# A change to a kernel

A Trainium2 kernel in raw Bass. Each change is traced through the code before it is run; then its result is given, and at the end why.

## The inputs

From the reference program:

~~~python
D_MODEL = 1024
BATCH = 1
SEQ = 512
DEPTH = 2
HEAD_DIM = 64
ROPE_THETA = 10000.0
EPS = 1e-6
NEG_INF = -1e30
Q_BLOCK = 128
MLA_HEADS = 8
MLA_Q_RANK = 256
MLA_KV_RANK = 128
MLA_NOPE_DIM = 64
MLA_ROPE_DIM = 32
MLA_V_DIM = 64
DIL_PATTERNS = ((128, 1), (512, 4), (2048, 16))
DIL_HEADS_PER_GROUP = 4
DIL_HEADS = DIL_HEADS_PER_GROUP * len(DIL_PATTERNS)
BAND_BLOCK = 128
NA_HEADS = 8
NA_KH = 8
NA_KW = 16
GRID_W = 64
N_BRANCH = 3
D_FF = -(-(8 * D_MODEL) // (3 * 256)) * 256
A_COLS = MLA_Q_RANK + MLA_KV_RANK + MLA_ROPE_DIM
B_COLS = 3 * DIL_HEADS * HEAD_DIM
C_COLS = 3 * NA_HEADS * HEAD_DIM
G_COLS = N_BRANCH * D_MODEL
IN_COLS = A_COLS + B_COLS + C_COLS + G_COLS
IN_SPLITS = (MLA_Q_RANK, MLA_Q_RANK + MLA_KV_RANK, A_COLS, A_COLS + B_COLS, A_COLS + B_COLS + C_COLS)
A_OUT = MLA_HEADS * MLA_V_DIM
B_OUT = DIL_HEADS_PER_GROUP * HEAD_DIM
C_OUT = NA_HEADS * HEAD_DIM
ATTN_W = D_MODEL // 2
N_Q_HEADS = ATTN_W // HEAD_DIM
N_KV_HEADS = N_Q_HEADS // 4
def setup_inputs(seed=0):
    out = dict(first_inputs(seed))
    for name, value in second_inputs(seed + 1).items():
        if name != "x":
            out[name + "_2"] = value
    return out
def setup_inputs(seed=0):
    import zlib
    import numpy as np
    out = dict(_drawn_inputs(seed))
    spreads = {}
    factors = {'g_mix': 8.0,
     'g_q': 8.0,
     'g_kv': 8.0,
     'rpb': 4.804,
     'g_ffn': 5.306,
     'g_final': 5.468,
     'b_ada_2': 8.0,
     'q_gain_2': 8.0,
     'k_gain_2': 8.0,
     'ln_b_2': 3.899}
    for name, (base, spread) in spreads.items():
        noise = np.random.default_rng([zlib.crc32(name.encode()), seed]).standard_normal(out[name].shape)
        drawn = base * np.exp(spread * noise) if base else spread * noise
        out[name] = __import__('jax').numpy.asarray(drawn.astype(out[name].dtype))
    for name, factor in factors.items():
        out[name] = (out[name] * factor).astype(out[name].dtype)
    return out
~~~

## The kernel

This version passes the check below. Parts that the changes do not touch are left out, as marked.

~~~python
from contextlib import ExitStack, contextmanager
import numpy as np
import concourse.bass as bass
from concourse import mybir
F32 = mybir.dt.float32
F32R = mybir.dt.float32r
ALU = mybir.AluOpType
ACT = mybir.ActivationFunctionType
AX_X = mybir.AxisListType.X
P = 128
T = 512
D = 1024
DC = D // P
DEPTH = 2
NQB = T // P
HALF_T = T // 2 + 2
HD = 64
EPS = 1e-6
LN_EPS = 1e-5
NEG = -1e30
THETA = 10000.0
GRID = 64
ROWS = T // GRID
UNIT = DC * P
# ... lines 25 to 45 left out
B_Q, B_K, B_KREST = 0, 12, (16, 10, 17, 11)
ALPHA = (2 * DEPTH) ** 0.25
IN2_UNITS = 22
ADA_UNITS = 24
N_V1 = 19
# ... lines 51 to 57 stand in the diff
    def next(self, n=1):
        self.k += n
        return self.base + self.k
    def now(self):
        return self.base + self.k
@contextmanager
def repeat(eng, times, counts):
    with eng.Fori(0, times) as i:
        before = [(c.base, c.k) for c, _ in counts]
        for c, per in counts:
            c.base, c.k = i * per + (c.base + c.k), 0
        yield i
        for c, per in counts:
            assert c.k == per, (counts.index((c, per)), c.k, per)
    for (c, per), (base, k) in zip(counts, before):
        c.base, c.k = base, k + per * times
def build(nc, d):
    ctx = ExitStack()
    with ctx:
# ... lines 77 to 84 left out
        def own(name, shape, dt=F32):
            return at(name, shape, room(4 * int(np.prod(shape[1:]))), dt)
# ... lines 87 to 95 left out
        s32 = at("s32", [P, DC, T], scr)
# ... lines 97 to 117 left out
        lnsq = at("lnsq", [P, DC, T], hd)
# ... lines 119 to 138 left out
        tmp = [pt[:].rearrange("p a b -> p (a b)")[:, i * T:(i + 1) * T] for i in range(3)]
# ... lines 140 to 147 left out
        cst = own("cst", [P, 2 * P + 4])
        ident, perm16 = cst[:, 0:P], cst[:, P:2 * P]
        ones, headsel = cst[:, 2 * P:2 * P + 1], cst[:, 2 * P + 2:2 * P + 4]
        v1_all = own("v1_all", [P, DEPTH + 1, N_V1])
        v1 = own("v1", [P, N_V1])
        gnext = own("gnext", [P, DC])
# ... lines 154 to 163 stand in the diff
        rs = own("rs", [P, 40])
        nt = own("nt", [P, 40])
        negmax = own("negmax", [P, 4])
# ... lines 167 to 172 stand in the diff
        def sem(name):
            return ctx.enter_context(nc.semaphore(name))
        landed = [sem(f"landed{s}") for s in range(2)]
        hi_made = sem("hi_made")
# ... lines 177 to 179 left out
        unit_done = [sem(f"unit_done{s}") for s in range(2)]
        bank_free = [sem(f"bank_free{b}") for b in range(2)]
        ada_step = sem("ada_step")
        ada_used = [sem(f"ada_used{s}") for s in range(2)]
# ... lines 184 to 189 stand in the diff
        std_ready = sem("std_ready")
        rs_ready = sem("rs_ready")
        rsb_done = sem("rsb_done")
        hn_ready = sem("hn_ready")
        hhi_ready = sem("hhi_ready")
        h_ready = sem("h_ready")
# ... lines 196 to 200 left out
        ln_ready = sem("ln_ready")
# ... lines 202 to 225 left out
        y_ready = sem("y_ready")
# ... lines 227 to 234 left out
        mod_ready = sem("mod_ready")
# ... lines 236 to 251 left out
        rope_in, in_rope = sem("rope_in"), sem("in_rope")
# ... lines 253 to 258 left out
        def c_order(b, dst, src):
            return (dst.rearrange("p f (r c) -> p f c r", r=ROWS)[:, :, 16 * b:16 * b + 16, :],
                    src.rearrange("p f (c r) -> p f c r", r=ROWS))
        K_PAIRS = A_HEADS // 2
        KV_STEPS = K_PAIRS + NQB
        UNITS_1 = (77, 76)
        X_COLS = 2 * NQB + len(C_VSTART)
# ... lines 266 to 271 stand in the diff
            split_n = [Count(), Count()]
            ud_n, ada_n = [Count(1), Count(1)], [Count(), Count()]
            ln_n, kv_n, rope_n = Count(), Count(), Count()
            def load(s, src, cols=UNIT, wait=True):
                if wait:
                    sp.wait_ge(split[s], split_n[s].next())
                to = raw[:, s, :]
                if cols < UNIT:
                    to = to.rearrange("p (h c) -> p h c", h=2)[:, :, 0:cols // 2]
                    src = src.rearrange("p (h c) -> p h c", h=2)
                sp.dma_start(to, src).then_inc(landed[s], 16)
            def load_ada(s, src):
                sp.wait_ge(ada_used[s], ada_n[s].next())
                sp.dma_start(raw[:, s, :], src).then_inc(landed[s], 16)
            for t, name in ((v1_all, "v1"), (cst, "cst")):
                sp.dma_start(t[:], d[name]).then_inc(in_cst, 16)
            for i, sm in enumerate(in_x):
                r = slice(2 * i, 2 * i + 2)
                sp.dma_start(x[:, r], d["xT"][:, r]).then_inc(sm, 16)
            sp.dma_start(rope[:], d["rope_b"]).then_inc(in_rope, 16)
            with repeat(sp, DEPTH, [(split_n[0], UNITS_1[0]), (split_n[1], UNITS_1[1]), (rope_n, 3),
# ... lines 293 to 331 left out
                for part, n in enumerate(FF_PARTS):
                    with repeat(sp, n, [(split_n[0], 1), (split_n[1], 1)]) as j:
                        for s in range(2):
                            load(s, d["w13"][lay, j + 8 * part, s])
                    with repeat(sp, DC // 2, [(split_n[0], 1), (split_n[1], 1)]) as j:
                        for s in range(2):
                            load(s, d["w2_%d" % part][lay, 2 * j + s], n * P)
            sp.wait_ge(in_rope, 16 * (DEPTH + 1))
            sp.dma_start(rope[:], d["rope_2"]).then_inc(rope_in, 16)
# ... lines 341 to 350 stand in the diff
                        load(s, d["w_in2"][lay, 2 * j + (2 + s)])
                for s in range(2):
                    load(s, d["w_out"][lay, s])
                for s in range(2):
                    sp.wait_ge(unit_done[s], ud_n[s].next(11))
                sp.dma_start(dft[:], d["dft"]).then_inc(dft_in, 16)
# ... lines 357 to 361 left out
            for c in range(0, DC, 2):
                sp.wait_ge(ln_ready, ln_n.next(2))
                sp.dma_start(d["out"][:, c:c + 2], x[:, c:c + 2]).then_inc(out_done, 16)
            sp.wait_ge(out_done, 16 * (DC // 2))
        @block.gpsimd
        def _(pool):
            land_n, hi_n = [Count(), Count()], Count()
            done_n = [Count(), Count()]
            step_n, sq_n, ln_n, s_n = Count(), Count(), Count(), Count()
# ... lines 371 to 381 left out
            def ada(thirds):
                for third in thirds:
                    acc = ada_acc[:, third, :]
# ... lines 385 to 396 left out
            def pair_sums(src, ready, count):
                for c in range(0, DC - 2, 2):
                    pool.wait_ge(ready, count.next(2))
                    pool.tensor_tensor(lnsq[:, c], src[:, c], src[:, c + 1], ALU.add).then_inc(pair_ready, 1)
                count.next(2)
            def pairs(n, cols=UNIT):
                with repeat(pool, n, [(land_n[0], 16), (land_n[1], 16), (done_n[0], 1), (done_n[1], 1), (hi_n, 4)]):
                    for s in range(2):
                        cut(s, cols)
            pool.wait_ge(dve_step, 1)
            with repeat(pool, DEPTH, [(land_n[0], (UNITS_1[0] + 12) * 16), (land_n[1], (UNITS_1[1] + 12) * 16),
# ... lines 408 to 421 left out
                with repeat(pool, DC // 2, [(land_n[0], 80), (land_n[1], 80), (done_n[0], 5), (done_n[1], 5),
                                            (hi_n, 20)]):
                    for e in range(2):
                        for k in range(5):
                            cut((5 * e + k) % 2, UNIT if k < 4 else 2 * P)
                pairs(DC // 2)
# ... lines 428 to 443 stand in the diff
            free_n = [Count(), Count()]
            ada_n = [Count(), Count()]
            sum_n, rs_n, h_n, pair_n, col_n, gl_n = Count(), Count(), Count(), Count(), Count(), Count()
            fin_n, c_n, cs_n, tr_n, nope_n = Count(), Count(), Count(), Count(), Count()
            p_n, pt_n, on_n, y_n, nm_n, mod_n = Count(), Count(), Count(), Count(), Count(), Count()
            pr_n, mg_n, kv_n, bs_n, kz_n, rb_n = Count(), Count(), Count(), Count(), Count(), Count()
            qn_n, qs_n, chu_n, dft_n, fou_n, y2_n, ex_n = Count(), Count(), Count(), Count(), Count(), Count(), Count()
            def tiles(bank, s, n, moving, rest, m=P, half=None, each=None):
                out = ps[bank][0:m, :]
                per = n // 2 if half is None else n
                for c in range(n):
                    part, k = (c // per, c % per) if half is None else (half, c)
                    w = slice(part * HALF + k * m, part * HALF + (k + 1) * m)
                    if each:
                        pe.wait_ge(*each(c))
                    if k == 0:
                        pe.wait_ge((half_split, split)[part][s], split_n[s].now())
# ... lines 461 to 466 left out
            def unit(s, n, moving, rest, m=P, each=None):
                pe.wait_ge(bank_free[s], free_n[s].next())
                split_n[s].next()
                tiles(s, s, n, moving, rest, m, each=each).then_inc(unit_done[s], 1)
            def pairs(times, n, moving, rest, each=None):
                if each:
                    unit(0, n, moving, rest, each=each)
                    unit(1, n, moving, rest)
                with repeat(pe, times - 1 if each else times,
                            [(split_n[0], 1), (split_n[1], 1), (free_n[0], 1), (free_n[1], 1)]):
                    for s in range(2):
                        unit(s, n, moving, rest)
# ... lines 479 to 493 stand in the diff
                                            vals[:, col + blk:col + blk + 1].to_broadcast([P, P]), ident,
                                            start=True, stop=True)
                return last
            def square_sums():
                return token_sums([s32[:, 0]], waits=[(sum_ready, sum_n.next())])
            def spread_rs(bank=7):
                pe.wait_ge(rs_ready, rs_n.next())
                spread(rs, 0, bank).then_inc(rsb_done, 1)
# ... lines 502 to 554 left out
            with repeat(pe, DEPTH, [(split_n[0], UNITS_1[0]), (split_n[1], UNITS_1[1]), (free_n[0], 55), (free_n[1], 55),
# ... lines 556 to 763 left out
                pe.wait_ge(gl_ready, gl_n.now() + 3)
                pairs(DC // 2, DC, mg[:, 0:DC], mg[:, DC:2 * DC], each=chunk_by_chunk(mg_ready, mg_n, DC))
                h_n.next(DC)
                for part, n in enumerate(FF_PARTS):
                    if part == 0:
                        unit(0, DC, h_hi, h_lo, each=chunk_by_chunk(h_ready, h_n, DC))
                        square_sums().then_inc(nsum_done, 1)
                        unit(1, DC, h_hi, h_lo)
                        spread_rs()
                        rb_n.next()
# ... lines 774 to 803 stand in the diff
                    for blk in range(NQB):
                        last = nc.tensor.matmul(ps[6][:, 10 * blk + 2 * t:10 * blk + 2 * t + 2],
                                                sqt[:, t, blk * P:(blk + 1) * P], headsel, start=True, stop=True)
                    return last
                free_0 = [free_n[s].now() + 1 for s in range(2)]
# ... lines 809 to 813 left out
                head_sums(4).then_inc(nsum_done, 1)
                pe.wait_ge(bank_free[1], free_0[1] + 3)
# ... lines 816 to 820 left out
                pe.wait_ge(rs_ready, rs_n.next())
                def q_spread(t):
                    for blk in range(NQB):
                        for e in range(2):
                            col = 10 * blk + 2 * t + e
# ... lines 826 to 848 left out
                def last_gate():
                    unit(1, DC, h_hi, h_lo)
                    pe.wait_ge(rope_in, 32)
                    for i in range(8):
                        t, blk = i // 4, i % 4
# ... lines 854 to 857 left out
                def gates_read():
                    pe.wait_ge(ch_used, chu_n.next(2))
                    for b in range(2):
                        pe.wait_ge(bank_free[b], free_n[b].now() + 1)
# ... lines 862 to 868 left out
                pe.wait_ge(dft_in, dft_n.next(16))
# ... lines 870 to 875 left out
                pe.wait_ge(in_fmix, ex_n.next(16))
                for t in range(2):
                    pe.wait_ge(fou_ready, fou_n.next())
                    nc.tensor.matmul(ps[2 + t][:], fmix[:, t, :], fou[:, t, :],
# ... lines 880 to 889 stand in the diff
            free_n = [Count(1), Count(1)]
            var_n, hn_n, fin_n, sum_n, gl_n, ff_n = Count(), Count(), Count(), Count(), Count(3), Count()
            proj_n, c_n = Count(), Count()
            nm_n, t_n, yt_n = Count(), Count(), Count()
            m_n, kv_n = Count(), Count()
            ch_n, tok_n, y2_n, mod_n, yg_n = Count(), Count(), Count(), Count(), Count()
            def copy_out(s, dst, src, scale=1.0, func=ACT.Copy, m=P):
                act.wait_ge(unit_done[s], ud_n[s].next())
                nc.scalar.activation(dst, src, func, scale=scale).then_inc(bank_free[s], 1)
            def root(cols, first=0):
                act.wait_ge(var_ready, var_n.next())
                nc.scalar.activation(std[:, first:first + cols], var[:, first:first + cols], ACT.Sqrt).then_inc(std_ready, 1)
            def gained(c, gain):
                nc.scalar.activation(h[:, c, :], x[:, c, :], ACT.Copy, scale=gain[:, c:c + 1]).then_inc(hhi_ready, 1)
                nc.scalar.activation(s32[:, c, :], x[:, c, :], ACT.Square).then_inc(sq_ready, 1)
            def next_input(gain):
                for c in range(DC):
                    act.wait_ge(bank_free[c % 2], free_n[c % 2].next())
                    gained(c, gain)
            def attention(n_heads, cols, src, move_pt, y_out, ring, gated=False, between=None):
                n = NQB * n_heads
                ahead = max(2, len(ring) - 1)
                chunks = cols // P
# ... lines 913 to 947 left out
            with repeat(act, DEPTH, [(ud_n[0], UNITS_1[0]), (ud_n[1], UNITS_1[1]), (free_n[0], 55), (free_n[1], 55), (var_n, 3),
# ... lines 949 to 1008 left out
                for i, bank in ((2, 3), (3, 4), (6, 7), (7, 1)):
                    act.wait_ge(proj_done, proj_n.now() + i + 1)
                    pair = i % 2 + i // 4 * 2
# ... lines 1012 to 1014 left out
                for pair in range(K_PAIRS):
                    bank = (0, 2, 3, 4)[pair]
# ... lines 1017 to 1055 left out
                for part, n in enumerate(FF_PARTS):
                    with repeat(act, n, [(ud_n[0], 1), (ud_n[1], 1), (free_n[0], 1), (free_n[1], 1), (ff_n, 1)]) as j:
                        ud_n[0].next()
                        ud_n[1].next()
                        act.wait_ge(bank_free[0], free_n[0].next())
                        nc.scalar.activation(prob[:, 0, 0:T], tmp[1], ACT.Silu).then_inc(silu_ready, 1)
                        free_n[1].next()
                        act.wait_ge(ff_ready, ff_n.next())
                        nc.scalar.activation(y[:, bass.ds(j, 1), :].rearrange("p a t -> p (a t)"), tmp[0],
                                             ACT.Copy).then_inc(mhi_ready, 1)
                    for s in range(2):
                        ud_n[s].next(DC // 2)
# ... lines 1068 to 1091 stand in the diff
                        nc.scalar.activation(qk2[:, bass.ds(2 * j + s, 1), :].rearrange("p a t -> p (a t)"), ps[s][:], ACT.Copy)
                        nc.scalar.activation(sqt[:, bass.ds(2 * j + s, 1), :].rearrange("p a t -> p (a t)"), ps[s][:],
                                             ACT.Square).then_inc(bank_free[s], 1)
                act.wait_ge(unit_done[0], ud_n[0].next())
                nc.scalar.activation(qk2[:, 4, :], ps[0][:], ACT.Copy)
                nc.scalar.activation(sqt[:, 4, :], ps[0][:], ACT.Square).then_inc(bank_free[0], 1)
# ... lines 1098 to 1104 left out
                def lead(t):
                    act.wait_ge(fin_done, fin_n.next() + 2)
# ... lines 1107 to 1124 left out
                def last_gate():
                    gate(7)
                    for i in range(8):
                        t, blk = i // 4, i % 4
                        act.wait_ge(ch_done, ch_n.next())
# ... lines 1130 to 1136 left out
                for t in range(2):
                    act.wait_ge(tok_done, tok_n.next())
                    nc.scalar.activation(odd[:, t, :], ps[4 + t][:, 0:HALF_T], ACT.Copy).then_inc(odd_ready, 1)
                for t in range(2, 4):
# ... lines 1141 to 1150 stand in the diff
            ud_n = [Count(1), Count(1)]
            free_n = [Count(1), Count(1)]
            nsum_n, std_n, rsb_n, hhi_n, rb_n = Count(), Count(), Count(), Count(), Count()
            post_n, proj_n, ch_n = Count(), Count(), Count()
            s_n, t_n, o_n, yt_n, yhi_n, bias_n = Count(), Count(), Count(), Count(), Count(), Count()
            adone_n, sq_n, pair_n, ln_n = Count(), Count(), Count(), Count()
            sig_n, mhi_n, mg_n, pr_n, ir_n, si_n = Count(), Count(), Count(), Count(3), Count(), Count()
            swap_n, turned_n = [Count(), Count()], Count()
            qb_n, odd_n, mix_n, y2hi_n, qhi_n, bl_n = Count(), Count(), Count(), Count(), Count(), Count()
            def step(instruction):
                instruction.then_inc(dve_step, 1)
                dve.wait_ge(dve_step, st_n.next())
            def roots(cols, first=0, signal=True):
                r = slice(first, first + cols)
                dve.wait_ge(std_ready, std_n.next())
                step(nc.vector.reciprocal(rs[:, r], std[:, r]))
                step(nc.vector.tensor_tensor(nt[:, r], rs[:, r], rs[:, r], ALU.mult))
                step(nc.vector.scalar_tensor_tensor(out=nt[:, r], in0=nt[:, r], scalar=-0.5,
                                                    in1=var[:, r], op0=ALU.mult, op1=ALU.mult))
                last = nc.vector.scalar_tensor_tensor(out=rs[:, r], in0=nt[:, r], scalar=1.5, in1=rs[:, r],
                                                      op0=ALU.add, op1=ALU.mult)
                last.then_inc(rs_ready, 1) if signal else step(last)
            def variance(bank, cols, first, width, eps):
                return nc.vector.tensor_scalar(var[:, first:first + cols], ps[bank][:, 0:cols], 1.0 / width, eps,
                                               ALU.mult, ALU.add)
            def x_norm(cols):
                dve.wait_ge(nsum_done, nsum_n.next())
                variance(6, cols, 0, D, EPS).then_inc(var_ready, 1)
                roots(cols)
# ... lines 1180 to 1184 left out
            def rest_and_square(c, gain):
# ... lines 1186 to 1189 left out
                if c > 0:
                    added = nc.vector.tensor_tensor(s32[:, 0, :], s32[:, 0, :], s32[:, c, :], ALU.add)
# ... lines 1192 to 1197 left out
            def attention(n_heads, cols, maximum, move_pt, y_out, ring, gated=False, between=None):
                n = NQB * n_heads
                ob = (7, 1)
                def smax(i):
                    dve.wait_ge(s_done, s_n.next())
                    src = maximum(i // n_heads, i % n_heads, i)
                    nc.vector.tensor_reduce(negmax[:, i % 4:i % 4 + 1], src, AX_X, ALU.max,
                                            negate=True).then_inc(nm_ready, 1)
                for i in range(n + 4):
# ... lines 1207 to 1216 left out
                    if i > 0 and i % n_heads == 0 and i <= n:
                        qb = i // n_heads - 1
                        dve.wait_ge(o_done, o_n.next())
# ... lines 1220 to 1225 left out
                    if gated and i > 2 and (i - 2) % n_heads == 0:
                        qb = (i - 2) // n_heads - 1
                        dve.wait_ge(yt_done, yt_n.next())
# ... lines 1229 to 1231 left out
                    if i > 3 and (i - 3) % n_heads == 0:
                        qb = (i - 3) // n_heads - 1
                        dve.wait_ge(yhi_ready, yhi_n.next())
                        hi_, src = y_out(qb, 0)
# ... lines 1236 to 1241 stand in the diff
                                         (pr_used, 3)]):
                nc.vector.memset(dummy[:, i:i + 1], 0.0).then_inc(sm, v)
            dve.wait_ge(in_cst, 16 * N_CST)
            for c in range(DC):
                dve.wait_ge(in_x[c // 2], 16)
                rest_and_square(c, v1_all[:, 0, :])
            with repeat(dve, DEPTH, [(st_n, STEPS_1), (ud_n[0], UNITS_1[0]), (ud_n[1], UNITS_1[1]), (free_n[0], 55), (free_n[1], 55),
# ... lines 1249 to 1379 left out
                def c_keys(first, units):
                    for t in range(2):
                        dve.wait_ge(unit_done[t], ud_n[t].next(units))
                        for half in range(2):
                            r = slice(HD * half, HD * half + HD)
                            to, frm = by_column(kc_[r, 2 * (first + t) + half, :], ps[t][r, :])
                            _, by = by_column(kc_[r, 2 * (first + t) + half, :], rsb[r, :])
# ... lines 1387 to 1435 left out
                for part, n in enumerate(FF_PARTS):
                    with repeat(dve, n, [(ud_n[0], 1), (ud_n[1], 1), (free_n[0], 1), (free_n[1], 1), (si_n, 1), (mhi_n, 1), (mg_n, 1)]) as j:
                        dve.wait_ge(unit_done[0], ud_n[0].next())
                        nc.vector.tensor_tensor(tmp[1], ps[0][:], rsb[:], ALU.mult).then_inc(bank_free[0], 1)
                        dve.wait_ge(unit_done[1], ud_n[1].next())
                        nc.vector.tensor_tensor(tmp[2], ps[1][:], rsb[:], ALU.mult).then_inc(bank_free[1], 1)
                        free_n[0].next()
                        dve.wait_ge(mg_ready, mg_n.now())
                        mg_n.next()
                        dve.wait_ge(silu_ready, si_n.next())
                        dve.wait_ge(bank_free[1], free_n[1].next())
                        nc.vector.tensor_tensor(tmp[0], tmp[2], prob[:, 0, 0:T], ALU.mult).then_inc(ff_ready, 1)
                        dve.wait_ge(mhi_ready, mhi_n.next())
                        nc.vector.tensor_tensor(y[:, bass.ds(j + 8, 1), :].rearrange("p a t -> p (a t)"), tmp[0],
                                                y[:, bass.ds(j, 1), :].rearrange("p a t -> p (a t)").bitcast(F32),
                                                ALU.subtract).then_inc(mg_ready, 1)
                    if part < 2:
# ... lines 1453 to 1501 stand in the diff
                dve.wait_ge(post_done, post_n.next())
                nc.vector.tensor_copy(v2[:], ps[7][:].rearrange("p (c e) -> p c e", e=P)).then_inc(fin_done, 1)
                def q_rest(t):
                    dve.wait_ge(qhi_ready, qhi_n.next())
# ... lines 1506 to 1559 left out
                for t in range(2):
                    dve.wait_ge(odd_ready, odd_n.next())
                    mid = T // 2
                    nc.vector.tensor_tensor(fou[:, t, 0:mid + 1], ps[2 + t][:, 0:mid + 1], odd[:, t, 0:mid + 1], ALU.add)
                    nc.vector.tensor_tensor(fou[:, t, mid + 1:T], ps[2 + t][:, mid - 1:0:-1], odd[:, t, mid - 1:0:-1],
                                            ALU.subtract).then_inc(fou_ready, 1)
                for t in range(2):
                    dve.wait_ge(mix_done, mix_n.next())
                    four = (cvu, cvy)[t][:]
                    nc.vector.tensor_tensor(four, ps[2 + t][:], sg[:, 6 + t, :], ALU.mult).then_inc(y2_ready, 1)
# ... lines 1570 to 1587 stand in the diff
    def angles(dim):
        inv = np.power(f(THETA), -np.arange(0, dim, 2, dtype=f) / f(dim)).astype(f)
        a = (pos[:, None] * inv[None, :]).astype(f)
        return np.cos(a).T.astype(f), np.sin(a).T.astype(f)
# ... lines 1592 to 1597 left out
    inv = (f(1.0) / np.power(f(THETA), np.arange(0, half, 2, dtype=f) / f(half))).astype(f)
    parts = []
# ... lines 1600 to 1615 left out
        first = np.clip(qc - 8, 0, GRID - 16)
# ... lines 1617 to 1634 left out
def kernel(**inputs):
# ... lines 1636 to 1643 left out
    def blocks(first, n, width=P):
        return [np.arange(first + width * i, first + width * (i + 1)) for i in range(n)]
    def column(v):
# ... lines 1647 to 1692 left out
        gfin=column(a["g_final"]), cvec=column(a["c_2"][0]),
# ... lines 1694 to 1703 left out
~~~

## The check

Each version is built for the chip and then run in the instruction-level simulator with its race detector on. The run must end, and the outputs must be finite and agree with the reference within bounds. A version can fail by a data race, a semaphore race, a deadlock, NaN or inf, wrong values, a read of memory that it has not written, or a refusal by the build. The simulator fills memory that was never written with NaN and refuses most reads of bytes that still belong to an earlier tile. The race detector takes semaphore waits and drains, with what follows from them, as order. Queue order serves between TensorE's matmuls and transposes, except in the row-tile case below; on another engine it does not order a compute instruction's write after an earlier compute instruction's read, whatever the distance. It also counts as data races, when nothing orders them, two engines on one PSUM bank and 32-partition quadrant, reads included; two matmuls from different row tiles of one tiling mode into one bank and quadrant; and two Pool instructions in which different Q7 cores both read or both write the same 16 partitions, the cores being counted from each operand's start partition. A wait on an engine's compute instruction covers its earlier compute instructions. Most reads of SBUF or PSUM bytes last written under another tensor's name are refused, padding included.

## Change 1, to the kernel above

~~~diff
--- before.py
+++ after.py
@@ -51,7 +51,6 @@
 N_V2 = 48
 STEPS_1 = (2 + 3 + 2 + 2 + 6 + NQB * (B_HEADS + 1) + 2 + NQB + NQB * (C_HEADS + 1) + DC
            + 2 * (DC - 2) + 3)
-STEPS_2 = (3 + 3 * 3 + 3 + 5 + NQB + 2 * 5 + DC)
 class Count:
     def __init__(self, start=0):
         self.base, self.k = start, 0
@@ -154,10 +153,8 @@
         rs2 = own("rs2", [P, NQB])
         gfin = own("gfin", [P, DC])
         v2_all = own("v2_all", [P, DEPTH, N_V2])
-        vec = own("vec", [P, N_V2])
         qg8 = own("qg8", [P, 1])
         cvec = own("cvec", [P, DC])
-        mod = own("mod", [P, ADA_UNITS])
         mod_all = own("mod_all", [P, DEPTH, ADA_UNITS])
         var = own("var", [P, 40])
         std = own("std", [P, 40])
@@ -167,6 +164,8 @@
         den = own("den", [P, 2, 8])
         rden = own("rden", [P, 8])
         one = own("one", [P, 1])
+        inv = own("inv", [P, 2], F32R)
+        inv_d, inv_p = inv[:, 0:1].bitcast(F32), inv[:, 1:2].bitcast(F32)
         dummy = own("dummy", [P, 16])
         otok = own("otok", [P, T])
         ps = [ctx.enter_context(nc.psum_tensor(f"ps{b}", [P, T], F32)) for b in range(8)]
@@ -184,6 +183,7 @@
         ada_done = sem("ada_done")
         sq_ready = sem("sq_ready")
         sum_ready = sem("sum_ready")
+        mean_done = sem("mean_done")
         pair_ready = sem("pair_ready")
         nsum_done = sem("nsum_done")
         var_ready = sem("var_ready")
@@ -266,6 +266,8 @@
         AT_PHASE, AT_COL, AT_C = NQB, 2 * NQB, 16
         sqa = [ada_acc[:, 0, 0:T], ada_acc[:, 0, T:2 * T], ada_acc[:, 1, 0:T]]
         N_CST, N_TAB = 2, 5
+        SQ_1 = DC * (2 * DEPTH + 1)
+        FIRST_ORDER = [1, 2, 3, 4, 5, 6, 7, 0]
         block = ctx.enter_context(nc.Block())
         @block.sync
         def _(sp):
@@ -341,10 +343,13 @@
             sp.dma_start(chdft[:], d["chdft"]).then_inc(rope_in, 16)
             for s in range(2):
                 ud_n[s].next(UNITS_1[s] * DEPTH)
-            with repeat(sp, DEPTH, [(split_n[0], 15), (split_n[1], 15), (ud_n[0], 15), (ud_n[1], 15), (ln_n, DC)]) as lay:
+            for lay in range(DEPTH):
                 for s in range(2):
                     load(s, d["w_in2"][lay, s])
-                sp.wait_ge(ln_ready, ln_n.next(DC))
+                if lay == 0:
+                    sp.wait_ge(mod_ready, 1)
+                else:
+                    sp.wait_ge(ln_ready, ln_n.next(DC))
                 sp.dma_start(fmix[:], d["fmix"][lay]).then_inc(in_fmix, 16)
                 with repeat(sp, IN2_UNITS // 2 - 1, [(split_n[0], 1), (split_n[1], 1)]) as j:
                     for s in range(2):
@@ -428,16 +433,16 @@
                 for part, n in enumerate(FF_PARTS):
                     pairs(n)
                     pairs(DC // 2, n * P)
-            sq_n.next(DC * (2 * DEPTH + 1))
-            with repeat(pool, DEPTH, [(land_n[0], 15 * 16), (land_n[1], 15 * 16), (done_n[0], 15), (done_n[1], 15),
-                                      (hi_n, 60), (sq_n, 2 * DC), (ln_n, DC)]):
+            sq_n.next(SQ_1)
+            for lay in range(DEPTH):
                 cut(0)
                 cut(1)
-                pair_sums(x, ln_ready, ln_n)
+                if lay > 0:
+                    pair_sums(x, ln_ready, ln_n)
                 pair_sums(lnsq, sq_ready, sq_n)
                 pairs(IN2_UNITS // 2 - 1)
                 pairs(DC // 2)
-                pair_sums(lnsq, sq_ready, sq_n)
+                sq_n.next(DC)
         @block.tensor
         def _(pe):
             split_n = [Count(1), Count(1)]
@@ -479,15 +484,15 @@
             def chunk_by_chunk(sm, count, n):
                 first = count.now() - n + 1
                 return lambda c: (sm, first + c)
-            def token_sums(chunks, bank=6, col=0, waits=None):
+            def token_sums(chunks, bank=6, col=0, waits=None, first=True, last=True):
                 for c, src in enumerate(chunks):
                     if waits:
                         pe.wait_ge(*waits[c])
                     for blk in range(NQB):
-                        last = nc.tensor.matmul(ps[bank][:, col + blk:col + blk + 1], src[:, blk * P:(blk + 1) * P],
-                                                ones, start=(c == 0 and blk == 0), stop=(c == len(chunks) - 1),
-                                                skip_group_check=True)
-                return last
+                        done = nc.tensor.matmul(ps[bank][:, col + blk:col + blk + 1], src[:, blk * P:(blk + 1) * P],
+                                                ones, start=(first and c == 0 and blk == 0),
+                                                stop=(last and c == len(chunks) - 1), skip_group_check=True)
+                return done
             def spread(vals, col, bank):
                 for blk in range(NQB):
                     last = nc.tensor.matmul(ps[bank][:, blk * P:(blk + 1) * P],
@@ -774,30 +779,41 @@
                     pairs(n - 1 if part == 0 else n, DC, h_hi, h_lo)
                     mg_n.next(n)
                     pairs(DC // 2, n, y[:, 0:n], y[:, 8:8 + n], each=chunk_by_chunk(mg_ready, mg_n, n))
-            square_sums().then_inc(nsum_done, 1)
-            spread_rs()
-            h_n.next(DC)
-            def partial_sums():
-                pair = pair_n.now()
+            sq_n = Count(SQ_1)
+            def chunk_sums(src, ready, count):
+                pair, done = pair_n.now(), count.now()
                 pair_n.next(3)
-                return [(lnsq[:, 0], (pair_ready, pair + 1)), (lnsq[:, 2], (pair_ready, pair + 2)),
-                        (lnsq[:, 4], (sum_ready, sum_n.next()))]
-            def layer_norm(parts):
-                for i, (part, wait) in enumerate(parts):
-                    pe.wait_ge(*wait)
-                    sums = nc.tensor.matmul(ps[5][:], ones.to_broadcast([P, P]), part, start=(i == 0),
+                count.next(DC)
+                return ([(lnsq[:, 2 * i], pair_ready, pair + i + 1) for i in range(3)]
+                        + [(src[:, c], ready, done + c + 1) for c in (DC - 2, DC - 1)])
+            def mean_of(parts, bank, column=inv_d):
+                for i, (part, sm, count) in enumerate(parts):
+                    pe.wait_ge(sm, count)
+                    last = nc.tensor.matmul(ps[bank][:], column.to_broadcast([P, P]), part, start=(i == 0),
                                             stop=(i == len(parts) - 1))
-                sums.then_inc(rsb_done, 1)
-                squares = partial_sums()
-                token_sums([part for part, _ in squares], waits=[wait for _, wait in squares]).then_inc(nsum_done, 1)
+                last.then_inc(mean_done, 1)
+            def norm_of_squares():
+                parts = chunk_sums(lnsq, sq_ready, sq_n)
+                token_sums([part for part, _, _ in parts], bank=6, col=NQB,
+                           waits=[(sm, count) for _, sm, count in parts]).then_inc(nsum_done, 1)
                 pe.wait_ge(rs_ready, rs_n.next())
                 spread(rs, 0, 7).then_inc(rsb_done, 1)
-            with repeat(pe, DEPTH, [(split_n[0], 15), (split_n[1], 15), (free_n[0], 15), (free_n[1], 15),
-                                    (sum_n, 4), (pair_n, 9), (rs_n, 3),
-                                    (h_n, DC), (qn_n, 5), (qs_n, 5), (fin_n, 6), (p_n, 32), (pt_n, 32), (on_n, 4), (nm_n, 32),
-                                    (y_n, 4), (chu_n, 8), (dft_n, 16), (fou_n, 2), (y2_n, 4), (ex_n, 16)]):
+            ln_n = Count()
+            for lay in range(DEPTH):
                 h_hi, h_lo = h[:, 0:DC], h[:, DC:2 * DC]
-                layer_norm(partial_sums())
+                if lay == 0:
+                    for c in range(DC):
+                        pe.wait_ge(h_ready, h_n.next())
+                        nc.tensor.matmul(ps[5][:], inv[:, 0:1].to_broadcast([P, P]), h_hi[:, c, :], start=(c == 0), stop=False)
+                        last = nc.tensor.matmul(ps[5][:], inv[:, 0:1].to_broadcast([P, P]), h_lo[:, c, :], start=False,
+                                                stop=(c == DC - 1))
+                    last.then_inc(mean_done, 1)
+                    square_sums().then_inc(nsum_done, 1)
+                    norm_of_squares()
+                    spread(rs, NQB, 5).then_inc(rsb_done, 1)
+                else:
+                    mean_of(chunk_sums(x, ln_ready, ln_n), 3)
+                    norm_of_squares()
                 h_n.next(DC)
                 def head_sums(t):
                     pe.wait_ge(bank_free[t % 2], free_0[t % 2] + t // 2 + 1)
@@ -880,10 +896,24 @@
                                      start=True, stop=True).then_inc(mix_done, 1)
                 y2_n.next(4)
                 others = chunk_by_chunk(y2_done, y2_n, 4)
-                pairs(DC // 2, DC, y[:, 0:DC], y[:, DC:2 * DC],
-                      each=lambda c: (y_ready, y_n.now()) if c < 4 else others(c - 4))
-                pe.wait_ge(bank_free[0], free_n[0].now() + 1)
-                layer_norm([(tmp[2], (sum_ready, sum_n.next())), (x[:, DC - 1, :], (bank_free[1], free_n[1].now() + 1))])
+                y_hi, y_lo = y[:, 0:DC], y[:, DC:2 * DC]
+                unit(0, DC, y_hi, y_lo, each=lambda c: (y_ready, y_n.now()) if c < 4 else others(c - 4))
+                unit(1, DC, y_hi, y_lo)
+                mean_of([(x[:, 0, :], bank_free[0], free_n[0].now() + 1)], 5, inv_p)
+                pairs(DC // 2 - 1, DC, y_hi, y_lo)
+                pe.wait_ge(sum_ready, sum_n.next())
+                nc.tensor.matmul(ps[5][:], inv_d.to_broadcast([P, P]), tmp[2], start=True, stop=False)
+                token_sums([tmp[2]], bank=4, last=False)
+                pe.wait_ge(sum_ready, sum_n.next())
+                token_sums([lnsq[:, 0]], bank=6, last=False)
+                pe.wait_ge(bank_free[1], free_n[1].now() + 1)
+                nc.tensor.matmul(ps[5][:], inv_d.to_broadcast([P, P]), x[:, DC - 1, :], start=False,
+                                 stop=True).then_inc(mean_done, 1)
+                token_sums([x[:, DC - 1, :]], bank=4, first=False)
+                pe.wait_ge(sq_ready, sq_n.next(DC))
+                token_sums([lnsq[:, DC - 1]], bank=6, first=False).then_inc(nsum_done, 1)
+                pe.wait_ge(rs_ready, rs_n.next())
+                spread(rs, 0, 7).then_inc(rsb_done, 1)
         @block.scalar
         def _(act):
             ud_n = [Count(1), Count(1)]
@@ -1068,24 +1098,19 @@
                         if part < 2:
                             free_n[s].next(DC // 2)
                 next_input(gnext[:])
-            root(NQB)
-            def layer_norm(emit):
+            for lay in range(DEPTH):
+                for k in range(DC):
+                    act.wait_ge(hn_ready, hn_n.next())
+                    c = FIRST_ORDER[k] if lay == 0 else k
+                    nc.scalar.activation(lnsq[:, k, :], s32[:, c, :], ACT.Square).then_inc(sq_ready, 1)
+                    if lay == 0 and k == 3:
+                        root(NQB, NQB)
+                root(NQB)
+                act.wait_ge(mod_ready, 1)
                 for c in range(DC):
                     act.wait_ge(hn_ready, hn_n.next())
-                    nc.scalar.activation(lnsq[:, c, :], s32[:, c, :], ACT.Square).then_inc(sq_ready, 1)
-                root(NQB)
-                for c in range(DC):
-                    act.wait_ge(hn_ready, hn_n.next())
-                    emit(c)
-            with repeat(act, DEPTH, [(ud_n[0], 15), (ud_n[1], 15), (var_n, 3), (hn_n, 4 * DC),
-                                     (nm_n, 32), (yg_n, 4), (ch_n, 8), (tok_n, 2), (y2_n, 4),
-                                     (mod_n, 1), (fin_n, 6)]):
-                def modulate(c):
-                    if c == 0:
-                        act.wait_ge(mod_ready, mod_n.next())
                     nc.scalar.activation(h[:, c, :], s32[:, c, :], ACT.Identity,
-                                         bias=mod[:, c:c + 1]).then_inc(hhi_ready, 1)
-                layer_norm(modulate)
+                                         bias=mod_all[:, lay, c:c + 1]).then_inc(hhi_ready, 1)
                 with repeat(act, 2, [(ud_n[0], 1), (ud_n[1], 1)]) as j:
                     for s in range(2):
                         act.wait_ge(unit_done[s], ud_n[s].next())
@@ -1141,10 +1166,17 @@
                     split_y2(t)
                 for s in range(2):
                     ud_n[s].next(DC // 2)
-                def affine(c):
+                    free_n[s].next(11)
+                for m in range(DC):
+                    act.wait_ge(bank_free[m % 2], free_n[m % 2].next())
+                    if m == 0:
+                        act.wait_ge(hn_ready, hn_n.next())
+                    nc.scalar.activation(lnsq[:, m, :], x[:, m, :], ACT.Square).then_inc(sq_ready, 1)
+                root(NQB)
+                for c in range(DC):
+                    act.wait_ge(hn_ready, hn_n.next())
                     nc.scalar.activation(x[:, c, :], s32[:, c, :], ACT.Identity,
-                                         bias=vec[:, 32 + c:33 + c]).then_inc(ln_ready, 1)
-                layer_norm(affine)
+                                         bias=v2_all[:, lay, 32 + c:33 + c]).then_inc(ln_ready, 1)
         @block.vector
         def _(dve):
             st_n = Count(1)
@@ -1236,6 +1268,8 @@
                         lo_, _ = y_out(qb, 1)
                         nc.vector.tensor_tensor(lo_, src, hi_.bitcast(F32), ALU.subtract).then_inc(y_ready, 1)
             nc.vector.memset(one[:], 1.0).then_inc(dve_step, 1)
+            nc.vector.memset(inv_d, 1.0 / D)
+            nc.vector.memset(inv_p, 1.0 / P)
             for i, (sm, v) in enumerate([(split[0], 1), (split[1], 1), (unit_done[0], 1), (unit_done[1], 1),
                                          (half_split[0], 1), (half_split[1], 1), (half_used[0], 1), (half_used[1], 1),
                                          (bank_free[0], 1), (bank_free[1], 1), (fin_done, 2), (gl_ready, 3),
@@ -1453,49 +1487,57 @@
                         residual()
                     else:
                         residual_and_input(gnext[:])
-            x_norm(NQB)
-            dve.wait_ge(rsb_done, rsb_n.next())
-            for c in range(DC):
-                nc.vector.scalar_tensor_tensor(out=x[:, c, :], in0=x[:, c, :], scalar=gfin[:, c:c + 1],
-                                               in1=ps[7][:], op0=ALU.mult, op1=ALU.mult).then_inc(ln_ready, 1)
-            dve.wait_ge(rope_in, 32)
             yt_n.next(12 * DEPTH)
-            def sum_up(src, ready, count):
-                acc = lnsq[:, 4, :]
-                dve.wait_ge(pair_ready, pair_n.next(3))
-                dve.wait_ge(ready, count.next(DC - 1))
-                step(nc.vector.tensor_tensor(acc, acc, src[:, DC - 2, :], ALU.add))
-                dve.wait_ge(ready, count.next())
-                nc.vector.tensor_tensor(acc, acc, src[:, DC - 1, :], ALU.add).then_inc(sum_ready, 1)
-            def layer_norm(gain, shift=None):
-                dve.wait_ge(rsb_done, rsb_n.next())
-                for c in range(DC):
-                    nc.vector.scalar_tensor_tensor(out=s32[:, c, :], in0=ps[5][:], scalar=-1.0 / D, in1=x[:, c, :],
-                                                   op0=ALU.mult, op1=ALU.add).then_inc(hn_ready, 1)
-                sum_up(lnsq, sq_ready, sq_n)
+            scales = mod_all[:, :, DC:3 * DC]
+            nc.vector.tensor_scalar(scales, scales, 1.0, None, ALU.add).then_inc(mod_ready, 1)
+            mean_n = Count()
+            for lay in range(DEPTH):
+                vec, mod = v2_all[:, lay, :], mod_all[:, lay, :]
+                first, second = slice(0, NQB), slice(NQB, 2 * NQB)
+                def input_chunk(c):
+                    if lay == 0:
+                        return nc.vector.scalar_tensor_tensor(out=s32[:, c, :], in0=x[:, c, :], scalar=gfin[:, c:c + 1],
+                                                              in1=ps[5][:], op0=ALU.mult, op1=ALU.subtract)
+                    return nc.vector.tensor_tensor(s32[:, c, :], x[:, c, :], ps[3][:], ALU.subtract)
+                dve.wait_ge(mean_done, mean_n.next())
+                for k in range(DC):
+                    if lay == 0 and k == 3:
+                        dve.wait_ge(nsum_done, nsum_n.next())
+                        nc.vector.tensor_scalar(var[:, second], ps[6][:, first], 1.0 / D, EPS, ALU.mult,
+                                                ALU.add).then_inc(var_ready, 1)
+                    if lay == 0 and k == 5:
+                        roots(NQB, NQB, signal=False)
+                        step(nc.vector.tensor_tensor(rs2[:], rs[:, second], rs[:, second], ALU.mult))
+                    input_chunk(FIRST_ORDER[k] if lay == 0 else k).then_inc(hn_ready, 1)
                 dve.wait_ge(nsum_done, nsum_n.next())
-                variance(6, NQB, 0, D, LN_EPS).then_inc(var_ready, 1)
-                roots(NQB)
+                if lay == 0:
+                    step(nc.vector.scalar_tensor_tensor(out=var[:, first], in0=ps[6][:, second], scalar=1.0 / D,
+                                                        in1=rs2[:], op0=ALU.mult, op1=ALU.mult))
+                    nc.vector.tensor_scalar(var[:, first], var[:, first], LN_EPS, None, ALU.add).then_inc(var_ready, 1)
+                    roots(NQB, signal=False)
+                    nc.vector.tensor_tensor(rs[:, first], rs[:, first], rs[:, second], ALU.mult).then_inc(rs_ready, 1)
+                else:
+                    nc.vector.tensor_scalar(var[:, first], ps[6][:, second], 1.0 / D, LN_EPS, ALU.mult,
+                                            ALU.add).then_inc(var_ready, 1)
+                    roots(NQB)
                 dve.wait_ge(rsb_done, rsb_n.next())
                 for c in range(DC + 2):
                     if c < DC:
-                        nc.vector.scalar_tensor_tensor(out=s32[:, c, :], in0=s32[:, c, :], scalar=gain[:, c:c + 1],
+                        nc.vector.scalar_tensor_tensor(out=s32[:, c, :], in0=s32[:, c, :], scalar=mod[:, DC + c:DC + c + 1],
                                                        in1=ps[7][:], op0=ALU.mult, op1=ALU.mult).then_inc(hn_ready, 1)
-                    if shift is not None and c >= 2:
+                    if c >= 2:
                         dve.wait_ge(hhi_ready, hhi_n.next())
                         nc.vector.scalar_tensor_tensor(out=h[:, DC + c - 2, :], in0=s32[:, c - 2, :],
-                                                       scalar=shift[:, c - 2:c - 1], in1=h[:, c - 2, :].bitcast(F32),
+                                                       scalar=mod[:, c - 2:c - 1], in1=h[:, c - 2, :].bitcast(F32),
                                                        op0=ALU.add, op1=ALU.subtract).then_inc(h_ready, 1)
-            with repeat(dve, DEPTH, [(st_n, STEPS_2), (ud_n[0], 15), (ud_n[1], 15), (nsum_n, 3), (std_n, 3), (rsb_n, 4),
-                                     (pair_n, 9), (sq_n, 2 * DC), (ln_n, DC), (free_n[0], 15), (free_n[1], 15),
-                                     (hhi_n, DC), (post_n, 6), (s_n, 32), (t_n, 32), (o_n, 4), (yt_n, 4), (yhi_n, 4),
-                                     (qb_n, 5), (odd_n, 2), (mix_n, 2), (y2hi_n, 4), (qhi_n, 5)]) as lay:
-                sum_up(x, ln_ready, ln_n)
-                step(nc.vector.tensor_copy(vec[:], v2_all[:, bass.ds(lay, 1), :].rearrange("p a v -> p (a v)")))
+                if lay == 0:
+                    dve.wait_ge(rsb_done, rsb_n.next())
+                    for c in range(DC):
+                        nc.vector.scalar_tensor_tensor(out=x[:, c, :], in0=x[:, c, :], scalar=gfin[:, c:c + 1],
+                                                       in1=ps[5][:], op0=ALU.mult, op1=ALU.mult)
+                    dve.wait_ge(rope_in, 32)
                 step(nc.vector.tensor_scalar(qg8[:], vec[:, 40:41], HD_SCALE, None, ALU.mult))
-                step(nc.vector.tensor_copy(mod[:], mod_all[:, bass.ds(lay, 1), :].rearrange("p a v -> p (a v)")))
-                nc.vector.tensor_scalar(mod[:, DC:3 * DC], mod[:, DC:3 * DC], 1.0, None, ALU.add).then_inc(mod_ready, 1)
-                layer_norm(mod[:, DC:2 * DC], shift=mod[:, 0:DC])
+                sq_n.next(DC)
                 dve.wait_ge(nsum_done, nsum_n.next())
                 variance(6, 40, 0, HD, EPS).then_inc(var_ready, 1)
                 roots(40)
@@ -1570,18 +1612,48 @@
                     put_y(2 + t, four)
                 for s in range(2):
                     ud_n[s].next(11)
-                def add_chunk(m):
-                    return nc.vector.tensor_tensor(tmp[2], x[:, 0, :] if m == 1 else tmp[2], x[:, m, :], ALU.add)
+                sq_0 = sq_n.now()
+                sq_n.next(DC)
                 for m in range(DC):
-                    step(nc.vector.tensor_scalar(tmp[m % 2], x[:, m, :], ALPHA, None, ALU.mult))
+                    if m == 0:
+                        step(nc.vector.tensor_scalar(tmp[0], x[:, 0, :], ALPHA, None, ALU.mult))
+                    else:
+                        if m == 1:
+                            dve.wait_ge(mean_done, mean_n.next())
+                        step(nc.vector.scalar_tensor_tensor(out=tmp[m % 2], in0=x[:, m, :], scalar=ALPHA, in1=ps[5][:],
+                                                            op0=ALU.mult, op1=ALU.subtract))
                     if m >= 2:
-                        added = add_chunk(m - 1)
-                    if m == DC - 1:
-                        added.then_inc(sum_ready, 1)
+                        added = nc.vector.tensor_tensor(tmp[2], x[:, 0, :] if m == 2 else tmp[2], x[:, m - 1, :], ALU.add)
+                        added.then_inc(sum_ready, 1) if m == DC - 1 else step(added)
+                        dve.wait_ge(sq_ready, sq_0 + m)
+                        added = nc.vector.tensor_tensor(lnsq[:, 0, :], lnsq[:, 0, :], lnsq[:, m - 1, :], ALU.add)
+                        added.then_inc(sum_ready, 1) if m == DC - 1 else step(added)
                     dve.wait_ge(unit_done[m % 2], ud_n[m % 2].next())
-                    nc.vector.scalar_tensor_tensor(out=x[:, m, :], in0=ps[m % 2][:], scalar=mod[:, 16 + m:17 + m],
-                                                   in1=tmp[m % 2], op0=ALU.mult, op1=ALU.add).then_inc(bank_free[m % 2], 1)
-                layer_norm(vec[:, 24:32])
+                    resid = nc.vector.scalar_tensor_tensor(out=x[:, m, :], in0=ps[m % 2][:], scalar=mod[:, 16 + m:17 + m],
+                                                           in1=tmp[m % 2], op0=ALU.mult, op1=ALU.add)
+                    resid.then_inc(bank_free[m % 2], 1)
+                    if m == 1:
+                        step(nc.vector.tensor_tensor(x[:, 0, :], x[:, 0, :], ps[5][:], ALU.subtract))
+                        nc.vector.memset(dummy[:, 13:14], 0.0).then_inc(hn_ready, 1)
+                def centre(c):
+                    return nc.vector.tensor_tensor(s32[:, c, :], x[:, c, :], ps[5][:], ALU.subtract)
+                dve.wait_ge(mean_done, mean_n.next())
+                centre(0)
+                dve.wait_ge(nsum_done, nsum_n.next())
+                nc.vector.tensor_scalar(nt[:, second], ps[4][:, first], 1.0 / D, None, ALU.mult)
+                step(nc.vector.tensor_scalar(var[:, first], ps[6][:, first], 1.0 / D, LN_EPS, ALU.mult, ALU.add))
+                step(nc.vector.tensor_tensor(nt[:, second], nt[:, second], nt[:, second], ALU.mult))
+                nc.vector.tensor_tensor(var[:, first], var[:, first], nt[:, second], ALU.subtract).then_inc(var_ready, 1)
+                centre(1)
+                roots(NQB)
+                for c in range(2, 4):
+                    centre(c)
+                dve.wait_ge(rsb_done, rsb_n.next())
+                for c in range(DC):
+                    if c + 4 < DC:
+                        step(centre(c + 4))
+                    nc.vector.scalar_tensor_tensor(out=s32[:, c, :], in0=s32[:, c, :], scalar=vec[:, 24 + c:25 + c],
+                                                   in1=ps[7][:], op0=ALU.mult, op1=ALU.mult).then_inc(hn_ready, 1)
 def tables():
     f = np.float32
     pos = np.arange(T, dtype=f)
~~~

### Trace

1. The hunks in order.
 - `STEPS_2`, `vec`, `mod` go. `inv` (F32R, [P,2]) arrives with F32 views `inv_d`, `inv_p`.
 - Semaphore `mean_done`; constants `SQ_1`, `FIRST_ORDER`.
 - SP: the second program's loop is unrolled; layer 0 waits `mod_ready` instead of `ln_ready` before `fmix`.
 - Pool: unrolled; `pair_sums(x, ...)` only for layer 1; the last `pair_sums` becomes `sq_n.next(DC)`.
 - PE: `token_sums` gets `first`/`last`; `chunk_sums`, `mean_of`, `norm_of_squares` are new. Layer 0 uses banks 5, 6, 7, layer 1 banks 3, 6, 7, the closing norm banks 4, 5, 6, 7.
 - ACT: squares in `FIRST_ORDER`, `root(NQB, NQB)` at k == 3, closing squares of `x`.
 - DVE: `inv` memsets, the fused first norm, the pivoted residual, the closing norm.

2. `inv`: who writes it first? `nc.vector.memset(inv_d, 1.0 / D)` and `inv_p` come early on DVE. PE first reads after `pe.wait_ge(h_ready, h_n.next())`, raised by much later DVE work, and a wait covers earlier instructions. Both values are powers of two, so the F32R read loses nothing. The stationary operand is a [P,P] broadcast, the moving one 512 wide, one bank: legal in shape.

3. Layer 0 mean and `s32`. PE sums `h_hi` and `h_lo` into bank 5 and raises `mean_done`. DVE then writes `s32[:, 1..3]` at k = 0..2. Does `square_sums`, or the accumulation into `s32[:, 0]`, still need those chunks? The adds of chunks 1 to 3 in `rest_and_square` precede the last chunk's `h_ready`, which PE awaited before `mean_done`. From k = 3 on, `nsum_done` has been awaited, and `square_sums` itself waited on `sum_ready`. Chunk 0, the operand of `square_sums`, is written at k = 7. This closes on the `FIRST_ORDER` list and the k == 3 wait.

4. Root handshake in layer 0. DVE raises `var_ready` at k = 3, writes chunk k = 3 and k = 4, then at k = 5 waits `std_ready`. ACT at k = 3 needs four `hn_ready`, which DVE has given by then, then runs `root(NQB, NQB)`. No cycle. The counts per layer 0 match: `nsum_done` is raised by `square_sums`, `norm_of_squares`, the head sums and the close, and waited four times by DVE. `rs_ready` is raised once for the input norm, since both `roots` calls have `signal=False`. `rsb_done` is raised for banks 7 and 5 and waited twice.

5. Bank 6 in layer 0. PE issues:
 `square_sums().then_inc(nsum_done, 1)`
 `norm_of_squares()`
 The first writes `ps[6][:, 0:4]`. DVE reads these columns at k == 3: `nc.vector.tensor_scalar(var[:, second], ps[6][:, first], 1.0 / D, EPS, ...)`. The second writes `ps[6][:, 4:8]` through `token_sums(..., bank=6, col=NQB, waits=...)`. The columns differ, but the bank and all four quadrants are the same. Is the DVE read ordered before PE's next write there?

6. Follow the waits on PE's first matmul of `norm_of_squares`. Its part is `(lnsq[:, 0], pair_ready, pair + 1)`. Pool raises that increment after `pool.wait_ge(ready, count.next(2))`, with `sq_n` starting at `SQ_1` = 8 * 5 = 40, so after `sq_ready` 42. The two squares are ACT's k = 0 and k = 1, which need only the first two `hn_ready` increments of this norm. DVE raises those from `input_chunk` at k = 0 and k = 1, before the bank 6 read at k = 3. Pool's preceding `cut(0)`, `cut(1)` handle weight units; their bodies are left out, but they are issued ahead of the pair sums and serve weight loads, and nothing printed makes them wait for the k = 3 read.

7. Does a later wait protect it? The second part, `pair + 2`, needs squares k = 2 and 3; `hn_ready` for k = 3 is raised after the DVE read of bank 6, so that wait covers the read. The third part is covered too. Only the four matmuls of the first part stand ahead of any such wait. `mean_done` and `nsum_done` run from PE to DVE, the wrong direction. No `rs_ready` or `bank_free` wait sits between `square_sums` and the first part. The read and those four writes are therefore unordered.

8. What this amounts to: the Trainium skill's PSUM page states that a TensorE write and a VectorE read on one bank and quadrant collide even with disjoint columns, and that guarding must be by bank and quadrant. The check counts it as a data race. The timing is also close: DVE has one chunk (k = 2) to finish while ACT squares k = 1 and Pool adds a pair, so in time the read may come first. By semaphores there is no order at all. The `start=True` of the first part clears bits, not data, so the values in columns 0:4 survive; the fault is the bank access, not a lost sum.

9. Layer 1's norm. `mean_of(chunk_sums(x, ln_ready, ln_n), 3)` uses bank 3; `norm_of_squares` again uses bank 6 columns 4:8. DVE's previous bank 6 read is the closing `var` of layer 0, long before the `ln_ready` increments that PE awaits. This closes.

10. Bank 5 in layer 0: `spread(rs, NQB, 5)` overwrites the mean. The eight `input_chunk` reads come before the DVE instruction raising `rs_ready`, which PE awaited. Closed.

11. The closing norm. After m = 1, PE's `mean_of(..., 5, inv_p)` awaited `bank_free[0]`, which covers the write of `x[:, 0]`; DVE centres it after `mean_done`. ACT's square of chunk 0 waits `hn_ready`, raised after the stepped subtraction. For m = 2..7, `dve.wait_ge(sq_ready, sq_0 + m)` covers square m - 1. At m = 7 the two `sum_ready` increments follow the last `ps[5]` read in that loop, so PE's rewrite of bank 5 is ordered. Banks 4 and 6 are read by DVE only after `nsum_done`, and PE then waits `rs_ready`. The variance is E[x²] minus mean² of pivoted data, which is algebraically sound.

12. `sq_n` on PE: 40, plus 8 in `chunk_sums`, plus 8 via `sq_n.next(DC)` at the close, matching ACT's 16 squares per layer; Pool skips the same 8.

13. Weighing: deadlock, counts and values close where printed. One pair remains open, DVE's k = 3 read of `ps[6][:, 0:4]` against PE's first `token_sums` matmuls in `ps[6][:, 4:8]`, with `pair_ready` reachable from k = 0 and 1 alone. It occurs in layer 0 before any output, and the missing order does not depend on the schedule. The forecast is a data race by PSUM bank conflict.

Verdict before the run: it fails with a data race (chance of passing: 12 in 100).

### Result

The version failed with a data race.

~~~text
PsumBankConflict: PSUM bank conflict (core 0): PE WRITE(ps6) and the earlier DVE READ(ps6) both use PSUM bank 6, partitions 0-31, and nothing orders them: the earlier instruction is DVE instruction #1158 and engine PE is only synchronized with DVE instructions through #1156.
Prior Instruction I-11651 : DVE TensorScalarPtr wait:S[nsum_done]>=7 out=[dt.float32@var_116_set+4:[[40, 128], [1, 4]]] in=[dt.float32@ps6_set:[[512, 128], [1, 4]], 0.0009765625, 0.000001] op0=AluOpType.mult reverse0=False op1=AluOpType.add reverse1=False apply_transpose=False is_tensor_scalar_addr=False is_scalar_tensor_tensor=False is_tensor_tensor_scan=False negate_second_output=False  update:S[var_ready]++1
Current Instruction I-5690 :  PE Matmult wait:S[pair_ready]>=1 out=[dt.float32@ps6_set+4:[[512, 128], [1, 1]]] in=[dt.float32@cst_106_set+256:[[260, 128], [1, 1]], dt.float32@lnsq_76_set:[[4096, 128], [1, 128]]] start_tensor_calc=True stop_tensor_calc=False tile_size=(128, 128) tile_position=(0, 0) 
~~~

## Trying a fix

Steps 5 to 7 found this. DVE #1158, adding 0.000001, is the k == 3 read of `ps[6]`; PE's `pair_ready` >= 1 wait reaches only #1156, the k = 1 chunk. PE needs `pair + 2` before its first write, whose squares follow that read.

~~~diff
--- before.py
+++ after.py
@@ -795,4 +795,5 @@
             def norm_of_squares():
                 parts = chunk_sums(lnsq, sq_ready, sq_n)
+                pe.wait_ge(pair_ready, parts[1][2])
                 token_sums([part for part, _, _ in parts], bank=6, col=NQB,
                            waits=[(sm, count) for _, sm, count in parts]).then_inc(nsum_done, 1)
~~~

The second pair needs ACT's k = 3 square, hence the k = 3 `hn_ready` that DVE raises after reading bank 6, so every write of `norm_of_squares` follows the read. No cycle arises: `square_sums` is issued before the wait, and Pool needs nothing later from PE. No count changes. The main risk is a second conflict behind this one, likely in left-out lines around the early use of `lnsq` or banks 4 and 5. Chance of passing: 85 in 100.

The patched version passed the check.

The run confirms, for the check, that PE's writes to bank 6 now follow the read; it was not run on a chip. The patch cures the fault. It gives up the first sums' overlap with the second pair, in layer 1 too, where step 9 shows no need; a wait under `lay == 0` would spare that. Of "whose squares follow that read", only k = 3's is true: `hn_ready` for k = 2 precedes the read.

## Why change 1 failed

Disjoint columns do not help: two engines on one bank and quadrant must be ordered. The check and the Trainium skill's PSUM page both say so.

In the passing kernel, `spread_rs()` made PE wait `rs_ready`, raised after DVE's `variance` read, before the next sums in bank 6. The change dropped that wait here.

On a chip, if the two overlap, the skill page gives `PSUM_COLLISION`, status 1004 and mostly wrong data for the reader. Whether they would overlap was not run.

The trace in hindsight. Steps 5 to 7 decided it and hold. Step 3 leaned on left-out lines of `rest_and_square` for the place of `h_ready`, and step 6 left the bodies of `cut` unread. The patched version keeps the `s32` order, the counters, the banks and the closing norm as they were, so its run settles for the check the places closed in steps 3, 4 and 9 to 12. In step 9 the added wait also stands ahead of layer 1's sums, but the order behind the previous read is there without it: PE's `rs_ready` wait in layer 0's close gives it, and `ln_ready` gives it again, as the printed code shows. The run says nothing of a chip. The trace named no second fault.

To carry over. When a fused norm lets PE start a second set of sums in a PSUM bank whose first sums another engine still has to read, trace each PE wait back to the last instruction it covers, and compare by bank and quadrant, not by column.
